# A change to a kernel

A Trainium2 kernel in raw Bass for eight cores. Each change is traced through the code before it is run; then its result is given, and at the end why.

## The inputs

From the reference program:

~~~python
D_MODEL = 1024
BATCH = 16
SEQ = 2048
DEPTH = 1
DEC_BATCH = 2
DEC_SEQ = 8192
HEAD_DIM = 64
N_Q_HEADS = 8
N_KV_HEADS = 2
GQA_GROUP = N_Q_HEADS // N_KV_HEADS
ATTN_WIDTH = N_Q_HEADS * HEAD_DIM
KV_WIDTH = N_KV_HEADS * HEAD_DIM
WINDOW = 128
BLOCK = 128
ROPE_THETA = 500000.0
ROT_DIM = HEAD_DIM // 4
N_FOURIER_GROUPS = 4
FOURIER_GROUP_WIDTH = 128
FOURIER_WIDTH = N_FOURIER_GROUPS * FOURIER_GROUP_WIDTH
N_BRANCHES = 2
IN_WIDTH = ATTN_WIDTH + 2 * KV_WIDTH + FOURIER_WIDTH + N_BRANCHES * D_MODEL
SPLITS = [ATTN_WIDTH, ATTN_WIDTH + KV_WIDTH, ATTN_WIDTH + 2 * KV_WIDTH,
          ATTN_WIDTH + 2 * KV_WIDTH + FOURIER_WIDTH]
D_FF = 4 * D_MODEL
N_META = 16
META_PAD = BLOCK - N_META
RMS_EPS = 1e-6
NEG_INF = -1e30
def setup_inputs(seed: int = 0) -> dict:
    key = jax.random.key(seed)
    ks = jax.random.split(key, 16)
    nrm = lambda k, shape, s: jax.random.normal(k, shape, jnp.float32) * s
    return {
        "x_prompt": nrm(ks[0], (BATCH, SEQ, D_MODEL), 1.0),
        "x_sample": nrm(ks[1], (DEC_BATCH, DEC_SEQ, D_MODEL), 1.0),
        "meta_tokens": nrm(ks[2], (N_META, D_MODEL), 1.0),
        "norm_mix_g": 1.0 + nrm(ks[3], (DEPTH, D_MODEL), 0.02),
        "w_in": nrm(ks[4], (DEPTH, D_MODEL, IN_WIDTH), D_MODEL ** -0.5),
        "b_gate": nrm(ks[5], (DEPTH, N_BRANCHES * D_MODEL), 0.1),
        "attn_sink": nrm(ks[6], (DEPTH, N_Q_HEADS), 0.5),
        "w_attn_out": nrm(ks[7], (DEPTH, ATTN_WIDTH, D_MODEL), ATTN_WIDTH ** -0.5),
        "w_fourier": nrm(ks[8], (DEPTH, FOURIER_WIDTH, D_MODEL), FOURIER_WIDTH ** -0.5),
        "w_out": nrm(ks[9], (DEPTH, D_MODEL, D_MODEL), D_MODEL ** -0.5),
        "norm_mlp_g": 1.0 + nrm(ks[10], (DEPTH, D_MODEL), 0.02),
        "w_mlp_up": nrm(ks[11], (DEPTH, D_MODEL, D_FF), D_MODEL ** -0.5),
        "w_mlp_down": nrm(ks[12], (DEPTH, D_FF, D_MODEL), D_FF ** -0.5),
        "norm_final_g": 1.0 + nrm(ks[13], (D_MODEL,), 0.02),
    }
~~~

## The kernel

This version passes the check below. Parts that the changes do not touch are left out, as marked.

~~~python
import numpy as np
import concourse.bass as bass
import concourse.mybir as mybir
from contextlib import ExitStack
from concourse.bass_utils import run_bass_kernel_spmd
F32 = mybir.dt.float32
BF16 = mybir.dt.bfloat16
AF = mybir.ActivationFunctionType
ALU = mybir.AluOpType
D = 1024
SEQ = 2048
DSEQ = 8192
NMETA = 16
LP = SEQ + NMETA
LS = DSEQ + NMETA
# ... lines 16 to 42 stand in the diff
    ang = (pos.astype(np.float32)[None, :] * inv[:, None]).astype(np.float32)
    c = np.cos(ang).astype(np.float32)
    s = np.sin(ang).astype(np.float32)
# ... lines 46 to 48 left out
def _consts(core):
    r = core % 4
    ident = np.eye(128, dtype=np.float32)
# ... lines 52 to 60 left out
    for j in range(8):
        c0 = 64 * (1 - j % 2)
        vones[:, j, c0:c0 + 64] = own[:, j:j + 1]
    pj = np.arange(128)[:, None]
    pi = np.arange(128)[None, :]
    mp = (pi <= pj).astype(np.float32)
    mn = (pj <= pi).astype(np.float32)
    masks = np.stack([mp, mn, mp * (1.0 if r > 0 else 0.0), mn * (1.0 if r < 3 else 0.0)], axis=1)
# ... lines 69 to 76 stand in the diff
    return {
# ... lines 78 to 84 stand in the diff
        self.sem = es.enter_context(nc.semaphore("s_" + name))
        self.step = step
        self.base = 0
    def after(self, i):
        return self.base + self.step * (i + 1)
    def close(self, n):
        self.base += self.step * n
class Bank:
    def __init__(self, nc, es, name, shape, dtype):
        self.tile = nc.alloc_psum_tensor(name, shape, dtype)
        self.full = es.enter_context(nc.semaphore("s_full_" + name))
        self.free = es.enter_context(nc.semaphore("s_free_" + name))
        self.uses = 0
class Psum:
    def __init__(self):
        self.book = {}
        self.turn = {}
# ... lines 102 to 109 left out
    def at(self, key):
        return self.book[key]
class Arena:
    def __init__(self, nc, base, end):
        self.nc, self.base, self.end, self.cur, self.n = nc, base, end, base, 0
    def alloc(self, shape, dtype):
        nbytes = int(np.prod(shape[1:])) * (4 if dtype == F32 else 2)
        nbytes = (nbytes + 63) // 64 * 64
        off = self.cur
        self.cur += nbytes
        assert self.cur <= self.end, ("SBUF arena overflow", self.cur, self.end)
        self.n += 1
        return self.nc.alloc_sbuf_tensor_at("sb%d_%d" % (self.base, self.n), list(shape), dtype, offset=off)
    def sub(self):
        return Arena(self.nc, self.cur, self.end)
def build_program():
    nc = bass.Bass("TRN2", target_bir_lowering=False)
    es = ExitStack()
    def din(name, shape):
        return nc.dram_tensor(name, list(shape), F32, kind="ExternalInput").ap()
    def scratch(name, shape):
        return nc.dram_tensor(name, list(shape), BF16).ap()
    xp = din("xp", [2, SEQ, D])
    xsr = din("xsr", [LS, D])
    meta = din("meta", [128, D])
# ... lines 135 to 143 left out
    w_up = din("w_up", [16, 128, 2048])
# ... lines 145 to 148 left out
    c_ident = din("c_ident", [128, 128])
    c_perm = din("c_perm", [128, 128])
    c_own = din("c_own", [128, 8])
# ... lines 152 to 169 stand in the diff
    V_scr = scratch("V_scr", [3, 18, 128, 192])
    fT_scr = scratch("fT_scr", [3, 4, 128, 4, 512])
    A = Arena(nc, SB_BASE, SB_END)
# ... lines 173 to 175 left out
    ident = A.alloc([128, 128], BF16)
# ... lines 177 to 183 left out
    W0 = A.sub()
    Wg = A.alloc([128, 8, 2048], BF16)
    Wao = A.alloc([128, 4, D], BF16)
    W1 = A.sub()
    Wout = A.alloc([128, 8, D], BF16)
    R3 = A.sub()
    Wqkv = A.alloc([128, 8, 768], BF16)
    Wu = A.alloc([128, 8, 512], BF16)
# ... lines 192 to 199 stand in the diff
    xst = [A.alloc([128, D], F32) for _ in range(4)]
    xns = [A.alloc([128, D], BF16) for _ in range(3)]
    xnTs = [A.alloc([128, 8, 128], BF16) for _ in range(3)]
    uss = [A.alloc([128, 512], BF16) for _ in range(3)]
    Vs = [A.alloc([128, 192], BF16) for _ in range(3)]
    kraws = [A.alloc([128, 128], BF16) for _ in range(2)]
    qraws = [A.alloc([128, 512], BF16) for _ in range(2)]
# ... lines 207 to 225 stand in the diff
    banks = [Bank(nc, es, "ps%d" % i, [128, 512], F32) for i in range(8)]
    RT1, RM1, RF = ("t1", banks[0:2]), ("m1", banks[2:6]), ("f1", banks[6:8])
    RALL = ("all", banks)
    RG, RAF, RO, RT2 = ("g", banks[0:4]), ("af", banks[4:8]), ("o", banks[0:4]), ("t2", banks[4:8])
    RUP4, RUP, RN, RS, RDN = ("u4", banks[0:4]), ("u", banks[0:2]), ("n", banks[2:6]), ("s", banks[6:8]), ("d", banks[0:4])
    PS = Psum()
    def sig(name, step=1):
        return Sig(nc, es, name, step)
    def slots(name, n):
        return [sig("%s%d" % (name, i), 16) for i in range(n)]
    S_cpool, S_csp, S_sink = sig("c_pool"), sig("c_sp"), sig("sink")
    S_wg, S_wao, S_wf, S_wout, S_wup, S_wdn = [sig(n) for n in ("wg", "wao", "wf", "wout", "wup", "wdn")]
# ... lines 238 to 251 stand in the diff
    S_ssq2, S_sq2, S_rs2, S_xn2 = [sig(n) for n in ("ssq2", "sq2", "rs2", "xn2")]
    S_mask, S_pv, S_rcp, S_den = [sig(n) for n in ("mask", "pv", "rcp", "den")]
    S_merge, S_sqr, S_fin, S_vw = [sig(n) for n in ("merge", "sqr", "fin", "vw")]
    def filled(e, key):
        b, u = PS.at(key)
        e.wait_ge(b.full, u + 1)
    def freed(e, key):
        b, u = PS.at(key)
        e.wait_ge(b.free, u + 1)
    def take(e, ring, key):
        b, u = PS.take(ring, key)
        if u:
            e.wait_ge(b.free, u)
        return b
# ... lines 266 to 282 stand in the diff
    has_k = [i for i, t in enumerate(tiles) if t["kvb"] is not None]
    has_ks = [i for i in has_k if tiles[i]["kvb"] != 18]
    has_q = [i for i, t in enumerate(tiles) if t["qt"] is not None]
    ui, ki, kj, qi = [{i: n for n, i in enumerate(l)} for l in (has_u, has_k, has_ks, has_q)]
    uo, n_uo = {}, [0, 0, 0]
    for i in has_u:
        for (sq, dst) in tiles[i]["uto"]:
            uo[(i, sq)] = n_uo[sq]
# ... lines 291 to 319 stand in the diff
    def stat(i, c):
        j = (i % 8) * 3 + c
        return stat_t[:, j:j + 1]
    def stored(e, slot, m):
        s_ = slot[m % len(slot)]
# ... lines 325 to 361 stand in the diff
            def transposed(i):
                n = tiles[i]["n"]
                e.wait_ge(S_xn.sem, S_xn.after(i))
                for hf in range(2):
                    b = take(e, RT1, ("T", i, hf))
                    for k in range(4):
                        kt = hf * 4 + k
                        ins = e.matmul(b.tile[:, k * 128:k * 128 + n], lhsT=xns[i % 3][0:n, kt * 128:(kt + 1) * 128],
                                       rhs=ident[0:n, 0:n], start=True, stop=True)
                    ins.then_inc(b.full, 1)
            def product_u(i):
                nu, xnT = tiles[i]["nu"], xnTs[i % 3]
                for hf in range(2):
                    freed(e, ("T", i, hf))
                if i in ui:
                    b = take(e, RM1, ("u", i))
                    for kt in range(8):
                        ins = e.matmul(b.tile[0:nu, :], lhsT=xnT[:, kt, 0:nu], rhs=Wu[:, kt, :],
                                       start=(kt == 0), stop=(kt == 7))
                    ins.then_inc(b.full, 1)
            def products_qkv(i):
# ... lines 383 to 390 left out
                if i in ki:
# ... lines 392 to 395 left out
                    for kt in range(8):
                        ins = e.matmul(b.tile[:, 128:128 + nu], lhsT=Wqkv[:, kt, 512:640], rhs=xnT[:, kt, 0:nu],
                                       start=(kt == 0), stop=(kt == 7))
                    ins.then_inc(b.full, 1)
            def permuted(i):
                nu = tiles[i]["nu"]
                if i in ki:
                    b, u = PS.at(("vk", i))
                    e.wait_ge(S_kc.sem, S_kc.after(ki[i]))
                    e.matmul(b.tile[:, 256:256 + nu], lhsT=perm[:], rhs=kraws[ki[i] % 2][:, 0:nu],
                             start=True, stop=True).then_inc(S_kp.sem, 1)
                if i in qi:
                    b = take(e, RM1, ("qp", i))
                    e.wait_ge(S_qraw.sem, S_qraw.after(qi[i]))
# ... lines 410 to 434 stand in the diff
                for g in range(4):
                    ins = e.matmul(b.tile[:, g * 128:(g + 1) * 128], lhsT=wut[:, g, kt * 128:(kt + 1) * 128],
                                   rhs=csf[:, :], start=True, stop=True)
                ins.then_inc(b.full, 1)
            e.wait_ge(S_cpool.sem, 16 * N_CPOOL)
# ... lines 440 to 461 left out
        def _(e):
            def load_x(i):
                if i >= 4:
                    e.wait_ge(S_xn.sem, S_xn.after(i - 4))
                e.dma_start(out=xst[i % 4][0:tiles[i]["n"], :], in_=tiles[i]["src"]).then_inc(S_x[i % 4].sem, 16)
            def load_tables(k):
                if k >= 2:
                    j = has_k[(k - 1) * TAB_GROUP - 1]
                    freed(e, ("vk", j))
                    freed(e, ("qp", max(q for q in has_q if q <= j)))
                for (tab, src) in ((ctL, c_rc), (stL, c_rs)):
# ... lines 473 to 504 stand in the diff
            e.dma_start(out=g1b[:], in_=g1[0:1, :].partition_broadcast(128)).then_inc(S_g1.sem, 16)
            for i in range(3):
                load_x(i)
            e.wait_ge(S_tabz.sem, S_tabz.after(0))
# ... lines 509 to 516 left out
            for i in range(N + 3):
# ... lines 518 to 525 left out
                    e.dma_start(out=xnT_scr[tiles[j]["qt"], :, :], in_=xnTs[j % 3][:].rearrange("p a b -> p (a b)")
                                ).then_inc(S_xo[qi[j] % 3].sem, 16)
# ... lines 528 to 530 left out
                    e.dma_start(out=V_scr[tiles[j]["sq"], tiles[j]["kvb"], :, :],
                                in_=Vs[kj[j] % 3][:, :]).then_inc(S_vo[kj[j] % 3].sem, 16)
                if i == ends[2] + 3:
# ... lines 534 to 540 stand in the diff
                around(F, m)
# ... lines 542 to 548 stand in the diff
                n = tiles[i]["n"]
                e.wait_ge(S_x[i % 4].sem, S_x[i % 4].after(i // 4))
# ... lines 551 to 555 left out
            def half_transposed(i):
                n = tiles[i]["n"]
                b, u = PS.at(("T", i, 0))
                e.wait_ge(b.full, u + 1)
# ... lines 560 to 567 left out
                nu = tiles[j]["nu"]
# ... lines 569 to 573 left out
                        for (sq, dst) in tiles[o]["uto"]:
                            stored(e, S_uo[sq], uo[(o, sq)])
                    e.activation(out=uss[ui[j] % 3][0:nu, :], in_=b.tile[0:nu, :], func=AF.Copy).then_inc(b.free, 1)
            def copies_qkv(j):
                nu = tiles[j]["nu"]
                if j in qi:
# ... lines 580 to 583 left out
                    e.activation(out=qraws[qi[j] % 2][:, :], in_=b.tile[:, :], func=AF.Copy).then_inc(S_qraw.sem, 1)
                if j in ki:
                    b, u = PS.at(("vk", j))
                    e.wait_ge(b.full, u + 1)
# ... lines 588 to 592 left out
                    if ki[j] >= 2:
                        e.wait_ge(S_kp.sem, S_kp.after(ki[j] - 2))
                    e.activation(out=kraws[ki[j] % 2][:, 0:nu], in_=b.tile[:, 128:128 + nu],
                                 func=AF.Copy).then_inc(S_kraw.sem, 1)
            def fourier(steps):
                for (F, m) in steps:
                    if m % 2 == 0:
# ... lines 600 to 610 stand in the diff
                    statistics(i + 2)
                if i < N:
# ... lines 613 to 624 left out
        def _(e):
# ... lines 626 to 649 left out
                n = tiles[i]["nu"]
# ... lines 651 to 675 left out
            def sines(i):
                n = tiles[i]["nu"]
                if i in ki:
# ... lines 679 to 684 left out
                    e.tensor_tensor(out=kt2[:, 0:n], in0=b.tile[:, 256:256 + n], in1=sn[:, c0:c0 + n],
                                    op=ALU.mult).then_inc(b.free, 1)
                if i in qi:
                    m = qi[i]
                    b, u = PS.at(("qp", i))
                    e.wait_ge(b.full, u + 1)
                    if m:
                        e.wait_ge(S_qrope.sem, S_qrope.after(m - 1))
                    e.tensor_tensor(out=qt2[:].rearrange("p (g q) -> p g q", g=4),
                                    in0=b.tile[:, :].rearrange("p (g q) -> p g q", g=4),
                                    in1=bass.AP(sn, c0, [[WTAB, 128], [0, 4], [1, 128]]),
                                    op=ALU.mult).then_inc(b.free, 1)
# ... lines 697 to 700 left out
            e.wait_ge(S_g1.sem, S_g1.after(0))
            e.tensor_scalar(out=g1b[:], in0=g1b[:], scalar1=float(np.sqrt(D)), scalar2=None,
# ... lines 703 to 708 stand in the diff
                if i < N:
                    half_transposed(i)
                fourier(place.get((i, 0), []))
                if i == ends[2] + 2:
                    e.wait_ge(S_csp.sem, 16 * N_CSP)
# ... lines 714 to 727 left out
        def _(e):
            def store_u(j):
                if j in ui:
# ... lines 731 to 739 stand in the diff
                if j not in kj:
                    e.tensor_tensor(out=kmP[0:64, 0:16], in0=kt1[m % 2][0:64, 0:nu], in1=kt2[0:64, 0:nu],
                                    op=ALU.add).then_inc(S_km.sem, 1)
                    e.wait_ge(S_km.sem, S_km.after(0))
                    e.tensor_tensor(out=kmP[64:128, 16:32], in0=kt1[m % 2][64:128, 0:nu],
                                    in1=kt2[64:128, 0:nu], op=ALU.add).then_inc(S_krope.sem, 1)
# ... lines 746 to 753 left out
                kc = tiles[j]["kvb"] * 128
                e.dma_start(out=kT_scr[tiles[j]["sq"], :, kc:kc + 128], in_=kTs[c % 2][:, :]).then_inc(S_ko[c % 2].sem, 16)
            def rope_q(j):
# ... lines 757 to 763 left out
                e.dma_start(out=qT_scr[tiles[j]["qt"], :, :], in_=qTs[m % 2][:, :]).then_inc(S_qo[m % 2].sem, 16)
            def fold(i):
                k = (i - 20) // 3
                if (i - 20) % 3 == 0:
                    if k:
                        e.wait_ge(S_wf.sem, k)
                    e.dma_start(out=wfa[:, :], in_=w_fa[k * 128:(k + 1) * 128, :]).then_inc(S_wfl.sem, 16)
                    e.dma_start(out=wfb[:, :], in_=w_fb[k * 128:(k + 1) * 128, :]).then_inc(S_wfl.sem, 16)
                if (i - 20) % 3 == 2:
                    e.wait_ge(S_wfl.sem, S_wfl.after(2 * k + 1))
                    e.tensor_tensor(out=Wf[:, k, :], in0=wfb[:, :], in1=wfa[:, :],
                                    op=ALU.add if k < 2 else ALU.subtract).then_inc(S_wf.sem, 1)
            def load_late(k):
                if k < 8:
# ... lines 778 to 783 stand in the diff
            for k in range(2):
# ... lines 785 to 791 stand in the diff
            e.dma_start(out=VmP[:].rearrange("p a b -> p (a b)"), in_=c_vones[:, :]).then_inc(S_cpool.sem, 16)
# ... lines 793 to 798 stand in the diff
            for i in range(N + 3):
                if 0 <= i - 1 < N:
                    store_u(i - 1)
                if i - 2 in ki:
                    rope_k(i - 2)
                if i - 2 in qi:
# ... lines 805 to 823 stand in the diff
            for k in range(2):
                stored(e, S_ko, len(has_ks) - 1 - k)
# ... lines 826 to 1305 left out
def kernel(x_prompt, x_sample, meta_tokens, norm_mix_g, w_in, b_gate, attn_sink, w_attn_out, w_fourier, w_out,
# ... lines 1307 to 1311 left out
    f = lambda a: np.ascontiguousarray(np.asarray(a, dtype=np.float32))
    x_prompt, x_sample = f(x_prompt), f(x_sample)
# ... lines 1314 to 1325 stand in the diff
    w_ao = np.ascontiguousarray(f(w_attn_out[0]).reshape(2, 4, 64, D).transpose(1, 0, 2, 3).reshape(512, D))
    shared = {
        "meta": f(np.tile(np.asarray(meta_tokens), (8, 1))), "w_qkv": w_qkv, "w_g": f(w_in[0][:, 1280:3328]), "b_gate": f(np.asarray(b_gate[0]).reshape(16, 128).T),
# ... lines 1329 to 1337 left out
    for c in range(8):
        r, sq = c % 4, c // 4
        m = dict(shared)
        m["xp"] = np.ascontiguousarray(x_prompt[2 * c:2 * c + 2])
        whole = np.concatenate([f(meta_tokens), x_sample[sq]], axis=0)
# ... lines 1343 to 1349 left out
        r, sq = c % 4, c // 4
# ... lines 1351 to 1353 left out
~~~

## The check

Each version is built for the chip and then run in the instruction-level simulator with its race detector on. The run must end, and the outputs must be finite and agree with the reference within bounds. A version can fail by a data race, a semaphore race, a deadlock, NaN or inf, wrong values, a read of memory that it has not written, or a refusal by the build. The simulator fills memory that was never written with NaN and refuses most reads of bytes that still belong to an earlier tile.

## Change 1, to the kernel above

~~~diff
--- before.py
+++ after.py
@@ -16,27 +16,27 @@
 DFF = 4096
 EPS = 1e-6
 THETA = 500000.0
-NA_P, NB_P, NBO_P = 24, 86, 86
-NA_S, NB_S, NBO_S = 76, 108, 27
+NA_P, NB_P, NBO_P = 86, 24, 24
+NA_S, NB_S, NBO_S = 108, 76, 20
+KA_P, KA_S = NA_P // 2 + 1, NA_S // 2 + 1
 OWN = 2048
 HALO = 128
 TAB_GROUP, TAB_TILES = 6, 54
 SB_BASE = 17408
 SB_END = 229376 - 64
 def _fourier_tables(L, Na, Nb, Nbo, kstart, n0):
-    na = np.arange(Na, dtype=np.int64)[:, None]
-    ja = np.arange(Na, dtype=np.int64)[None, :]
-    m = (na * (kstart + ja)) % Na
-    ang = 2 * np.pi * m / Na
-    c, s = np.cos(ang), np.sin(ang)
-    fa = np.concatenate([c, -s, -s, -c], axis=1) / np.sqrt(Na)
-    nb = np.arange(Nb, dtype=np.int64)[:, None, None]
-    kk = kstart + np.arange(Na, dtype=np.int64)[None, :, None] + Na * np.arange(Nbo, dtype=np.int64)[None, None, :]
+    Ka = Na // 2 + 1
+    ja = np.concatenate([[0, Na // 2], np.arange(1, Na // 2, dtype=np.int64)])
+    ang = 2 * np.pi * ((np.arange(Na, dtype=np.int64)[:, None] * ja[None, :]) % Na) / Na
+    fa = np.stack([np.cos(ang), -np.sin(ang)], axis=2).reshape(Na, 2 * Ka) / np.sqrt(Na)
+    nb = np.arange(Nb, dtype=np.int64)[:, None, None, None]
+    row = np.stack([ja, Na - ja], axis=1)[None, :, :, None]
+    kk = kstart + row + Na * np.arange(Nbo, dtype=np.int64)[None, None, None, :]
     phi = 2 * np.pi * (((nb + n0) * kk) % L) / L
-    tr = np.cos(phi) / np.sqrt(Nb)
-    ti = np.sin(phi) / np.sqrt(Nb)
-    tb = np.stack([tr, ti, -tr], axis=2)
-    return fa.astype(np.float32), np.ascontiguousarray(tb.reshape(Nb, -1)).astype(np.float32)
+    c, s = np.cos(phi) / np.sqrt(Nb), np.sin(phi) / np.sqrt(Nb)
+    sg = np.array([1.0, -1.0])[None, None, :, None]
+    tb = np.stack([np.stack([c, s], axis=2), np.stack([s * sg, -c * sg], axis=2)], axis=2)
+    return fa.astype(np.float32), tb.astype(np.float32)
 def _rope_tables(pos):
     half = 8
     inv = (np.float32(THETA) ** (-np.arange(half, dtype=np.float32) / np.float32(half))).astype(np.float32)
@@ -69,8 +69,13 @@
     ch = np.arange(128)
     ang = 2 * np.pi * ((ch[:, None] * ch[None, :]) % 128) / 128
     cs = np.concatenate([np.cos(ang)[:, 0:64], np.sin(ang)[:, 1:64], np.cos(ang)[:, 64:65]], axis=1) / np.sqrt(128.0)
-    fa_p, tb_p = _fourier_tables(LP, NA_P, NB_P, NBO_P, NMETA, 0)
-    fa_s, tb_s = _fourier_tables(LS, NA_S, NB_S, NBO_S, NMETA + OWN * r, NMETA + OWN * r)
+    fa_p, tb_p = _fourier_tables(LP, NA_P, NB_P, NBO_P, 0, 0)
+    tb_p = np.ascontiguousarray(tb_p.transpose(2, 0, 1, 3, 4, 5)).reshape(2 * NB_P, -1)
+    own0 = NMETA + OWN * r
+    fa_s, tb_s = _fourier_tables(LS, NA_S, NB_S, NBO_S, own0 // NA_S * NA_S, own0)
+    tb_s = np.ascontiguousarray(tb_s).reshape(NB_S, -1)
+    msel = np.zeros((128, 4, 128), np.float32)
+    msel[:, (own0 % NA_S) // 4 - 1, :] = ident
     lead = np.arange(NMETA + OWN * r - HALO, NMETA + OWN * r + OWN + HALO)
     rc, rs = _rope_tables(np.concatenate([lead, np.arange(128), NMETA + np.arange(SEQ), NMETA + np.arange(SEQ),
                                           np.zeros(128 * (TAB_TILES - 51), np.int64)]))
@@ -78,7 +83,7 @@
         "c_ident": ident, "c_perm": perm, "c_own": own, "c_vones": np.ascontiguousarray(vones.reshape(128, 1024)),
         "c_masks": np.ascontiguousarray(masks.reshape(128, 512)).astype(np.float32),
         "c_cs": cs.astype(np.float32), "c_fa_p": fa_p, "c_tb_p": tb_p, "c_fa_s": fa_s, "c_tb_s": tb_s,
-        "c_rc": rc, "c_rs": rs,
+        "c_rc": rc, "c_rs": rs, "c_msel": msel.reshape(128, 512),
     }
 class Sig:
     def __init__(self, nc, es, name, step=1):
@@ -152,18 +157,21 @@
     c_vones = din("c_vones", [128, 1024])
     c_masks = din("c_masks", [128, 512])
     c_cs = din("c_cs", [128, 128])
-    c_fa_p = din("c_fa_p", [NA_P, 4 * NA_P])
-    c_tb_p = din("c_tb_p", [NB_P, NA_P * 3 * NBO_P])
-    c_fa_s = din("c_fa_s", [NA_S, 4 * NA_S])
-    c_tb_s = din("c_tb_s", [NB_S, NA_S * 3 * NBO_S])
+    c_fa_p = din("c_fa_p", [NA_P, 2 * KA_P])
+    c_tb_p = din("c_tb_p", [2 * NB_P, KA_P * 4 * NBO_P])
+    c_fa_s = din("c_fa_s", [NA_S, 2 * KA_S])
+    c_tb_s = din("c_tb_s", [NB_S, KA_S * 8 * NBO_S])
+    c_msel = din("c_msel", [128, 512])
     c_rc = din("c_rc", [16, TAB_TILES * 128])
     c_rs = din("c_rs", [16, TAB_TILES * 128])
     yp = nc.dram_tensor("yp", [2, SEQ, D], F32, kind="ExternalOutput").ap()
     ys = nc.dram_tensor("ys", [OWN, D], F32, kind="ExternalOutput").ap()
     wup_bf = scratch("wup_bf", [16, 128, 2048])
     wdn_bf = scratch("wdn_bf", [16, 128, 2048])
-    u_p = scratch("u_p", [2, 4, LP, 128])
-    u_s = scratch("u_s", [4, LS, 128])
+    u_p = scratch("u_p", [2, LP, 512])
+    u_s = scratch("u_s", [LS, 512])
+    y_p = scratch("y_p", [2, 2 * KA_P, NB_P, 512])
+    y_s = scratch("y_s", [2 * KA_S, NB_S, 512])
     xnT_scr = scratch("xnT_scr", [48, 128, D])
     qT_scr = scratch("qT_scr", [48, 128, 512])
     kT_scr = scratch("kT_scr", [3, 128, 18 * 128])
@@ -192,8 +200,9 @@
     g1b = A.alloc([128, D], F32)
     perm = A.alloc([128, 128], BF16)
     own = A.alloc([128, 8], F32)
-    fa_p = A.alloc([128, 4 * NA_P], BF16)
-    fa_s = A.alloc([128, 4 * NA_S], BF16)
+    fa_p = A.alloc([128, 2 * KA_P], BF16)
+    fa_s = A.alloc([128, 2 * KA_S], BF16)
+    msel = A.alloc([128, 4, 128], BF16)
     WTAB = TAB_GROUP * 128
     ctL = [A.alloc([128, WTAB], F32) for _ in range(2)]
     stL = [A.alloc([128, WTAB], F32) for _ in range(2)]
@@ -207,19 +216,23 @@
     kt1, kt2 = [A.alloc([128, 128], F32) for _ in range(2)], A.alloc([128, 128], F32)
     qt1, qt2 = [A.alloc([128, 512], F32) for _ in range(2)], A.alloc([128, 512], F32)
     kTs = [A.alloc([128, 128], BF16) for _ in range(2)]
+    KC_P, KC_S = 8, 5
+    FW = OWN + NA_S + 8
+    TB_p = A.alloc([128, KA_P, 2, 2, NBO_P], BF16)
     F0 = A.sub()
-    ug = A.alloc([128, 128, 128], BF16)
-    fT_s = A.alloc([128, LP], BF16)
-    F0 = A.sub()
-    TB_p = A.alloc([128, NA_P, 3, NBO_P], BF16)
-    TB_s = F0.alloc([128, NA_S, 3, NBO_S], BF16)
-    F0 = Arena(nc, F0.base - 32768 - 4160, F0.base - 4160 - 5120)
+    Yb_p = [A.alloc([128, KC_P, 512], BF16) for _ in range(2)]
+    frame = A.alloc([128, 4, FW], BF16)
+    fsp = A.alloc([128, FW], BF16)
+    souts = [A.alloc([128, 512], BF16) for _ in range(2)]
+    TB_s = W0.alloc([128, KA_S, 2, 2, 2, NBO_S], BF16)
+    Yb_s = [W0.alloc([128, 2 * KC_S, 512], BF16) for _ in range(2)]
+    assert W0.cur <= W1.base
+    ucs = [nc.alloc_sbuf_tensor_at("uc%d" % k, [128, 4, 512], BF16, offset=F0.base + 8192 + 4096 * k) for k in range(2)]
     wut = F0.alloc([128, 4, D], F32)
     csf = F0.alloc([128, 128], F32)
     wfa, wfb = F0.alloc([128, D], F32), F0.alloc([128, D], F32)
-    Y_s = W0.alloc([128, 128, 2 * NA_S], BF16)
-    assert W0.cur <= W1.base
-    Y_p = W1.alloc([128, 128, 2 * NA_P], BF16)
+    assert F0.cur <= A.cur
+    yas = [W1.alloc([128, 4, 512], BF16) for _ in range(3)]
     junk = W1.alloc([128, D], BF16)
     qTs = [W1.alloc([128, 512], BF16) for _ in range(2)]
     assert W1.cur <= R3.base
@@ -238,14 +251,15 @@
     S_zero, S_sexp, S_vz = [sig(n) for n in ("zero", "sexp", "vz")]
     S_wul, S_wfl = sig("wu_in", 16), sig("wf_in", 16)
     V_WG, V_WAO, V_WF, V_WOUT, V_WUP, V_WDN = 8 * 16, 4 * 16, 4, 8 * 16, 16 * 16, 16 * 16
-    N_CPOOL, N_CSP = 7, 4
+    N_CPOOL, N_CSP = 8, 4
     S_x, S_ssq, S_sq, S_rs, S_xn = slots("x_in", 4), sig("ssq"), sig("sq"), sig("rs"), sig("xn")
     S_kraw, S_qraw, S_krope, S_qrope, S_km = [sig(n) for n in ("kraw", "qraw", "krope", "qrope", "km")]
     S_uo = [slots("u%d_out" % s, 3) for s in range(3)]
     S_xo, S_vo, S_ko, S_qo = slots("xnT_out", 3), slots("v_out", 3), slots("k_out", 2), slots("q_out", 2)
-    S_tab, S_tabz, S_vset, S_tb = slots("tab", 2), sig("tabz"), sig("vset"), sig("tb", 16)
-    S_ug, S_fo, S_g1, S_g1s, S_kp = sig("ug_in", 16), sig("f_out", 16), sig("g1_in", 16), sig("g1s"), sig("kp")
-    S_kc, S_ugz = sig("kc"), sig("ugz")
+    S_tab, S_tabz, S_vset, S_tb = slots("tab", 2), sig("tabz"), sig("vset"), slots("tb", 2)
+    S_g1, S_g1s, S_kp, S_kc = sig("g1_in", 16), sig("g1s"), sig("kp"), sig("kc")
+    S_uc, S_ya, S_ybs, S_ybp = slots("uc_in", 2), slots("ya_out", 3), slots("ybs_in", 2), slots("ybp_in", 2)
+    S_fo, S_so = slots("f_out", 2), slots("so_out", 2)
     S_xh, S_yo = slots("xh_in", 4), slots("y_out", 4)
     S_xnl, S_fl, S_ql = slots("xnT_in", 2), sig("fT_in", 16), sig("qkv_in", 16)
     S_up, S_dn, S_dnu = slots("up_in", 3), slots("dn_in", 4), sig("dn_used")
@@ -266,17 +280,17 @@
     tiles = [dict(sq=2, src=xsr[LS - HALO:LS, :], n=128, nu=128, uto=[], kvb=0, qt=None)]
     for j in range(64):
         tiles.append(dict(sq=2, src=xsr[j * 128:(j + 1) * 128, :], n=128, nu=128,
-                          uto=[(2, u_s[:, j * 128:(j + 1) * 128, :])], kvb=j + 1 if j < 17 else None,
+                          uto=[(2, u_s[j * 128:(j + 1) * 128, :])], kvb=j + 1 if j < 17 else None,
                           qt=32 + j if j < 16 else None))
-    tiles.append(dict(sq=2, src=xsr[DSEQ:LS, :], n=16, nu=16, uto=[(2, u_s[:, DSEQ:LS, :])], kvb=None, qt=None))
-    tiles.append(dict(sq=0, src=meta[:, :], n=128, nu=NMETA, uto=[(s, u_p[s, :, 0:NMETA, :]) for s in range(2)], kvb=18,
+    tiles.append(dict(sq=2, src=xsr[DSEQ:LS, :], n=16, nu=16, uto=[(2, u_s[DSEQ:LS, :])], kvb=None, qt=None))
+    tiles.append(dict(sq=0, src=meta[:, :], n=128, nu=NMETA, uto=[(s, u_p[s, 0:NMETA, :]) for s in range(2)], kvb=18,
                       qt=None))
     ends = [None, None, 65]
     for s in range(2):
         for j in range(16):
             r0 = NMETA + j * 128
             tiles.append(dict(sq=s, src=xp[s, j * 128:(j + 1) * 128, :], n=128, nu=128,
-                              uto=[(s, u_p[s, :, r0:r0 + 128, :])], kvb=j, qt=s * 16 + j))
+                              uto=[(s, u_p[s, r0:r0 + 128, :])], kvb=j, qt=s * 16 + j))
         ends[s] = len(tiles) - 1
     N = len(tiles)
     has_u = [i for i, t in enumerate(tiles) if t["uto"]]
@@ -291,29 +305,38 @@
             n_uo[sq] += 1
     tab_at = {has_k[(k - 1) * TAB_GROUP - 1] + 3: k for k in range(2, (len(has_k) + TAB_GROUP - 1) // TAB_GROUP)}
     class Fourier:
-        def __init__(self, tag, sq, na, nb, nbo, fa, tb, ug, y, u_src):
-            self.tag, self.sq, self.na, self.nb, self.nbo, self.fa, self.tb = tag, sq, na, nb, nbo, fa, tb
-            self.ug, self.y, self.u_src = ug, y, u_src
-            self.a_n, self.b_n = 512 // (2 * na), 512 // nbo
-            self.parts = [(0, na)] if na < 64 else [(0, 64), (64, na)]
-            self.steps = []
-            for g in range(4):
-                for (kind, total, size) in (("A", 128, self.a_n), ("B", na, self.b_n)):
-                    for c in range(0, total, size):
-                        self.steps.append((kind, g, c, min(size, total - c), len(self.steps)))
+        def __init__(self, tag, sq, na, nb, nbo, kc, fa, tb, yb, u_src, y_scr, c0, q0):
+            self.tag, self.sq, self.na, self.nb, self.nbo, self.fa, self.tb, self.yb = tag, sq, na, nb, nbo, fa, tb, yb
+            self.u_src, self.y_scr, self.c0, self.q0 = u_src, y_scr, c0, q0
+            self.ka = na // 2 + 1
+            self.long = sq == 2
+            nq = -(-(self.ka - 2) // kc)
+            self.cuts = [0] + [2 + (self.ka - 2) * q // nq for q in range(nq + 1)]
+            self.nq, self.nc = nq + 1, nb // 4
+            self.steps = [("A", j, 0) for j in range(nb)] + [("B", q, g) for q in range(nq) for g in range(5)]
+            if self.long:
+                self.steps += [("C", g, t) for g in range(5) for t in range(4)]
+            self.number = {s: m for m, s in enumerate(self.steps)}
         def key(self, k):
-            kind, g, c, n, m = self.steps[k]
-            return (self.tag, kind, g, c)
-        def last(self, kind, g):
-            return max(m for (kd, gg, c, n, m) in self.steps if kd == kind and gg == g)
-    FS = Fourier("fs", 2, NA_S, NB_S, NBO_S, fa_s, TB_s, ug, Y_s, u_s)
-    FP = [Fourier("fp%d" % s, s, NA_P, NB_P, NBO_P, fa_p, TB_p, ug, Y_p, u_p[s]) for s in range(2)]
+            return (self.tag,) + self.steps[k]
+        def last(self, kind):
+            return max(m for m, s in enumerate(self.steps) if s[0] == kind)
+    FS = Fourier("fs", 2, NA_S, NB_S, NBO_S, KC_S, fa_s, TB_s, Yb_s, u_s, y_s, 0, 0)
+    FP = [Fourier("fp%d" % s, s, NA_P, NB_P, NBO_P, KC_P, fa_p, TB_p, Yb_p, u_p[s], y_p[s],
+                  NB_S // 4 + s * (NB_P // 4), s * (1 - (2 - KA_P) // KC_P)) for s in range(2)]
     order_f = [FS, FP[0], FP[1]]
     place = {}
-    for (F, i0, i1) in ((FS, ends[2] + 4, ends[0] + 4), (FP[0], ends[0] + 5, N + 2)):
+    i_m = ends[0] + 7
+    for (F, i0, i1) in ((FS, ends[2] + 4, i_m), (FP[0], i_m, N + 2)):
         where = [(i, q) for i in range(i0, i1) for q in range(4)]
-        for m in range(len(F.steps)):
-            place.setdefault(where[m * len(where) // len(F.steps)], []).append((F, m))
+        slots_f = []
+        for m, s in enumerate(F.steps):
+            if m and s[0] != F.steps[m - 1][0]:
+                slots_f += [None] * (12 if F.long else 8)
+            slots_f.append(m)
+        for k, m in enumerate(slots_f):
+            if m is not None:
+                place.setdefault(where[k * len(where) // len(slots_f)], []).append((F, m))
     in_tail = [(FP[1], m) for m in range(len(FP[1].steps))]
     def steps_at(i):
         return [x for q in range(4) for x in place.get((i, q), [])]
@@ -325,37 +348,47 @@
         e.wait_ge(s_.sem, s_.after(m // len(slot)))
     def read_by_pe(e, i):
         filled(e, ("vk" if i in ki else "u", i))
-    def evacuated(e, F, kind, g):
-        m = F.last(kind, g)
+    def evacuated(e, F, m):
         for k in (m - 1, m):
             freed(e, F.key(k))
-    def group_no(F, g):
-        return order_f.index(F) * 4 + g
-    def loads_before(F, g):
-        done = 0
-        for H in order_f:
-            for gg in range(4):
-                done += len(H.parts)
-                if H is F and gg == g:
-                    return done
     def evacuate(e, F, m, copy):
-        kind, g, c, n, _ = F.steps[m]
+        kind, j, g = F.steps[m]
         b, u = PS.at(F.key(m))
         if kind == "A":
-            if c < 2 * F.a_n:
-                if g:
-                    filled(e, F.key(F.last("B", g - 1)))
+            k = F.c0 + j // 4
+            if k >= 3:
+                stored(e, S_ya, k - 3)
+            dst, src = yas[k % 3][0:2 * F.ka, j % 4, :], b.tile[0:2 * F.ka, :]
+        elif kind == "B":
+            if j == 0 and g < 2:
+                if F is FP[0]:
+                    filled(e, FS.key(FS.last("C")))
                 elif F is FP[1]:
-                    filled(e, FP[0].key(FP[0].last("B", 3)))
-            dst = F.y[0:F.nb, c:c + n, :]
-            src = b.tile[0:F.nb, 0:n * 2 * F.na].rearrange("p (a b) -> p a b", b=2 * F.na)
+                    e.wait_ge(S_fo[0].sem, 16 * 5)
+            k0, n, rows = F.cuts[j], F.cuts[j + 1] - F.cuts[j], 128 if g < 4 else 4
+            tile_, row, at = (frame, 4 * FW, g * FW) if g < 4 else (fsp, FW, 0)
+            if j == 0:
+                dst = bass.AP(tile_, at, [[row, rows], [F.na, F.nbo], [F.na // 2, 2]])
+                src = b.tile[0:rows, 0:2 * F.nbo].rearrange("p (a b) -> p b a", b=F.nbo)
+            else:
+                f0 = k0 - 1
+                dst = bass.AP(tile_, at + f0, [[row, rows], [F.na - 2 * f0 - n + 1, 2], [F.na, F.nbo], [1, n]])
+                src = b.tile[0:rows, 0:2 * n * F.nbo].rearrange("p (h a b) -> p h b a", h=2, b=F.nbo)
         else:
-            if c < 2 * F.b_n and group_no(F, g):
-                e.wait_ge(S_fo.sem, S_fo.after(group_no(F, g) - 1))
-            dst = fT_s[:, 0:F.nbo * F.na].rearrange("p (b a) -> p b a", a=F.na)[:, :, c:c + n]
-            src = b.tile[:, 0:n * F.nbo].rearrange("p (a b) -> p b a", b=F.nbo)
+            k = F.number[("C", j, g)] - F.number[("C", 0, 0)]
+            if k >= 2:
+                stored(e, S_so, k - 2)
+            rows = 128 if j < 4 else 4
+            dst, src = souts[k % 2][0:rows, :], b.tile[0:rows, :]
         e.wait_ge(b.full, u + 1)
         copy(dst, src).then_inc(b.free, 1)
+    def folded_u(e, kt, copy):
+        b, u = PS.at(("wu", kt))
+        e.wait_ge(b.full, u + 1)
+        src = b.tile[:, :].rearrange("p (g c) -> p g c", g=4)
+        copy(Wu[:, kt, 0:256].rearrange("p (g c) -> p g c", g=4), src[:, :, 0:64])
+        copy(Wu[:, kt, 256:508].rearrange("p (g c) -> p g c", g=4), src[:, :, 64:127])
+        copy(Wu[:, kt, 508:512].rearrange("p (g c) -> p g c", g=4), src[:, :, 127:128]).then_inc(b.free, 1)
     with nc.Block() as block:
         @block.tensor
         def _(e):
@@ -410,25 +443,47 @@
                     e.matmul(b.tile[:, :], lhsT=perm[:], rhs=qraws[qi[i] % 2][:, :],
                              start=True, stop=True).then_inc(b.full, 1)
             def fourier(F, m, ring):
-                kind, g, c, n, _ = F.steps[m]
+                kind, j, g = F.steps[m]
                 b = take(e, ring, F.key(m))
-                if kind == "A" and c == 0:
-                    e.wait_ge(S_ug.sem, S_ug.after(loads_before(F, g) - 1))
-                if kind == "B" and c == 0:
-                    evacuated(e, F, "A", g)
+                if kind == "A":
+                    k = F.c0 + j // 4
+                    if j % 4 == 0:
+                        e.wait_ge(S_uc[k % 2].sem, S_uc[k % 2].after(k // 2))
+                    e.matmul(b.tile[0:2 * F.ka, :], lhsT=F.fa[0:F.na, 0:2 * F.ka], rhs=ucs[k % 2][0:F.na, j % 4, :],
+                             start=True, stop=True).then_inc(b.full, 1)
+                elif kind == "B":
+                    if j == 0 and g == 0:
+                        t_ = S_tb[0 if F.long else 1]
+                        e.wait_ge(t_.sem, t_.after(0))
+                    k = F.q0 + j
                     if g == 0:
-                        e.wait_ge(S_tb.sem, S_tb.after(0 if F is FS else 1))
-                for j in range(n):
-                    if kind == "A":
-                        turned = 2 * F.na if (g >= 2 and (c + j) % 64 == 63) else 0
-                        ins = e.matmul(b.tile[:, j * 2 * F.na:(j + 1) * 2 * F.na], lhsT=F.ug[0:F.na, :, c + j],
-                                       rhs=F.fa[0:F.na, turned:turned + 2 * F.na], start=True, stop=True)
-                    else:
-                        for cc in range(2):
-                            ins = e.matmul(b.tile[:, j * F.nbo:(j + 1) * F.nbo], lhsT=F.y[0:F.nb, :, cc * F.na + c + j],
-                                           rhs=F.tb[0:F.nb, c + j, cc + (1 if g >= 2 else 0), :],
-                                           start=(cc == 0), stop=(cc == 1))
-                ins.then_inc(b.full, 1)
+                        if F.long:
+                            e.wait_ge(S_ybs[k % 2].sem, S_ybs[k % 2].after(k // 2))
+                        else:
+                            e.wait_ge(S_ybp[k % 2].sem, S_ybp[k % 2].after(k // 2 * 2 + 1))
+                    k0, n, rows = F.cuts[j], F.cuts[j + 1] - F.cuts[j], 128 if g < 4 else 4
+                    c0, kind_ = (g * 128, g // 2) if g < 4 else (508, 0)
+                    for i in range(n):
+                        h = 1 if j == 0 else 2
+                        out = bass.AP(b.tile, i * F.nbo, [[512, rows], [(2 * n - 1 - 2 * i) * F.nbo, h], [1, F.nbo]])
+                        if F.long:
+                            for ri in range(2):
+                                ins = e.matmul(out, lhsT=F.yb[k % 2][0:F.nb, 2 * i + ri, c0:c0 + rows],
+                                               rhs=F.tb[0:F.nb, k0 + i, ri, kind_, 0:h, :], start=(ri == 0), stop=(ri == 1))
+                        else:
+                            ins = e.matmul(out, lhsT=F.yb[k % 2][0:2 * F.nb, i, c0:c0 + rows],
+                                           rhs=F.tb[0:2 * F.nb, k0 + i, kind_, 0:h, :], start=True, stop=True)
+                    ins.then_inc(b.full, 1)
+                else:
+                    if j == 0 and g == 0:
+                        evacuated(e, F, F.last("B"))
+                    rows, src, at = (128, frame, j * FW) if j < 4 else (4, fsp, 0)
+                    row = 4 * FW if j < 4 else FW
+                    for s_ in range(4):
+                        ins = e.matmul(b.tile[0:rows, :], lhsT=msel[0:rows, s_, 0:rows],
+                                       rhs=bass.AP(src, at + 4 * (s_ + 1) + g * 512, [[row, rows], [1, 512]]),
+                                       start=(s_ == 0), stop=(s_ == 3))
+                    ins.then_inc(b.full, 1)
             e.wait_ge(S_wul.sem, S_wul.after(4))
             for kt in range(8):
                 b = take(e, RALL, ("wu", kt))
@@ -473,32 +528,65 @@
                     for b0 in (0, 64):
                         e.dma_start(out=tab[k % 2][b0:b0 + 16, :], in_=src[:, k * WTAB:(k + 1) * WTAB]
                                     ).then_inc(S_tab[k % 2].sem, 16)
-            def load_u(F, g):
-                for (p0, p1) in F.parts:
-                    e.dma_start(out=F.ug[p0:p1, 0:F.nb, :].rearrange("p b c -> p (b c)"),
-                                in_=F.u_src[g, p0 * F.nb:p1 * F.nb, :].rearrange("(na nb) c -> na (nb c)", nb=F.nb)
-                                ).then_inc(S_ug.sem, 16)
+            def load_u(F, j):
+                k = F.c0 + j
+                e.dma_start(out=ucs[k % 2][0:F.na, :, :].rearrange("p b c -> p (b c)"),
+                            in_=F.u_src.rearrange("(na nb) c -> na (nb c)", nb=F.nb)[:, j * 2048:(j + 1) * 2048]
+                            ).then_inc(S_uc[k % 2].sem, 16)
+            def load_y(F, j):
+                k, k0, n = F.q0 + j, F.cuts[j], F.cuts[j + 1] - F.cuts[j]
+                if F.long:
+                    e.dma_start(out=F.yb[k % 2][0:F.nb, 0:2 * n, :],
+                                in_=F.y_scr[2 * k0:2 * (k0 + n), :, :].rearrange("m b c -> b m c")
+                                ).then_inc(S_ybs[k % 2].sem, 16)
+                else:
+                    for ri in range(2):
+                        e.dma_start(out=F.yb[k % 2][ri * F.nb:(ri + 1) * F.nb, 0:n, :],
+                                    in_=F.y_scr.rearrange("(k r) b c -> r b k c", r=2)[ri, :, k0:k0 + n, :]
+                                    ).then_inc(S_ybp[k % 2].sem, 16)
             def first_u(F):
                 for k in range(3):
                     stored(e, S_uo[F.sq], n_uo[F.sq] - 1 - k)
                 if F is FS:
                     e.wait_ge(S_wf.sem, V_WF)
-                    e.wait_ge(S_ugz.sem, 1)
                 else:
                     H = order_f[order_f.index(F) - 1]
-                    filled(e, H.key(H.last("A", 3)))
-                load_u(F, 0)
+                    filled(e, H.key(H.last("A" if H is FS else "B")))
+                for j in range(2):
+                    load_u(F, j)
             def around(F, m):
-                kind, g, c, n, _ = F.steps[m]
-                if m != F.last(kind, g):
-                    return
-                if kind == "A" and g < 3:
-                    filled(e, F.key(m))
-                    load_u(F, g + 1)
-                if kind == "B":
-                    evacuated(e, F, "B", g)
-                    e.dma_start(out=fT_scr[F.sq, :, :, g, :].rearrange("s p c -> p s c"),
-                                in_=fT_s[:, 0:OWN].rearrange("p (s c) -> p s c", s=4)).then_inc(S_fo.sem, 16)
+                kind, j, g = F.steps[m]
+                if kind == "A" and j % 4 == 3:
+                    c = j // 4
+                    if c + 2 < F.nc:
+                        filled(e, F.key(m))
+                        load_u(F, c + 2)
+                    evacuated(e, F, m)
+                    k = F.c0 + c
+                    e.dma_start(out=F.y_scr[:, 4 * c:4 * c + 4, :].rearrange("m b c -> m (b c)"),
+                                in_=yas[k % 3][0:2 * F.ka, :, :].rearrange("m b c -> m (b c)")).then_inc(S_ya[k % 3].sem, 16)
+                    if c == F.nc - 1:
+                        for d in range(3):
+                            stored(e, S_ya, k - d)
+                        for q in range(2):
+                            load_y(F, q)
+                elif kind == "B":
+                    if g == 4 and j + 2 < F.nq:
+                        filled(e, F.key(m))
+                        load_y(F, j + 2)
+                    if m == F.last("B") and not F.long:
+                        evacuated(e, F, m)
+                        for gg in range(5):
+                            r0, r1 = ((0, 128), (0, 128), (0, 128), (0, 124), (124, 128))[gg]
+                            src = frame[0:r1, gg, NMETA:LP] if gg < 4 else fsp[0:4, NMETA:LP]
+                            e.dma_start(out=fT_scr[F.sq, :, r0:r1, min(gg, 3), :].rearrange("s p c -> p s c"),
+                                        in_=src.rearrange("p (s c) -> p s c", s=4)).then_inc(S_fo[F.sq].sem, 16)
+                elif kind == "C":
+                    k = F.number[("C", j, g)] - F.number[("C", 0, 0)]
+                    freed(e, F.key(m))
+                    r0, r1 = ((0, 128), (0, 128), (0, 128), (0, 124), (124, 128))[j]
+                    e.dma_start(out=fT_scr[2, g, r0:r1, min(j, 3), :], in_=souts[k % 2][0:r1 - r0, :]
+                                ).then_inc(S_so[k % 2].sem, 16)
             e.dma_start(out=csf[:], in_=c_cs[:, :]).then_inc(S_wul.sem, 16)
             for g in range(4):
                 e.dma_start(out=wut[:, g, :], in_=w_ut[g * 128:(g + 1) * 128, :]).then_inc(S_wul.sem, 16)
@@ -534,7 +622,7 @@
                     first_u(FS)
                 for (F, m) in steps_at(i):
                     around(F, m)
-                if i == ends[0] + 4:
+                if i == i_m - 1:
                     first_u(FP[0])
             first_u(FP[1])
             for (F, m) in in_tail:
@@ -542,7 +630,10 @@
             for (slot, m) in ((S_xo, len(has_q)), (S_vo, len(has_ks))):
                 for k in range(3):
                     stored(e, slot, m - 1 - k)
-            e.wait_ge(S_fo.sem, S_fo.after(11))
+            for s_ in S_fo:
+                e.wait_ge(s_.sem, 16 * 5)
+            for k in range(2):
+                stored(e, S_so, 19 - k)
         @block.scalar
         def _(e):
             def statistics(i):
@@ -600,11 +691,8 @@
                         evacuate(e, F, m, lambda dst, src: e.activation(out=dst, in_=src, func=AF.Copy))
             statistics(0)
             statistics(1)
-            for kt in range(8):
-                b, u = PS.at(("wu", kt))
-                e.wait_ge(b.full, u + 1)
-                e.activation(out=Wu[:, kt, :].rearrange("p (t g c) -> p t g c", t=2, g=4),
-                             in_=b.tile[:, :].rearrange("p (g t c) -> p t g c", t=2, g=4), func=AF.Copy).then_inc(b.free, 1)
+            for kt in range(0, 8, 2):
+                folded_u(e, kt, lambda dst, src: e.activation(out=dst, in_=src, func=AF.Copy))
             e.wait_ge(S_vset.sem, S_vset.after(0))
             for i in range(N + 2):
                 if i + 2 < N:
@@ -703,6 +791,8 @@
                             op0=ALU.mult).then_inc(S_g1s.sem, 1)
             e.wait_ge(S_g1s.sem, 1)
             normalized(0)
+            for kt in range(1, 8, 2):
+                folded_u(e, kt, lambda dst, src: e.tensor_copy(out=dst, in_=src))
             for i in range(N + 2):
                 if i + 1 < N:
                     normalized(i + 1)
@@ -731,9 +821,7 @@
                     nu = tiles[j]["nu"]
                     freed(e, ("u", j))
                     for (sq, dst) in tiles[j]["uto"]:
-                        e.dma_start(out=dst.rearrange("a n c -> n a c"),
-                                    in_=uss[ui[j] % 3][0:nu, :].rearrange("p (a c) -> p a c", a=4)
-                                    ).then_inc(S_uo[sq][uo[(j, sq)] % 3].sem, 16)
+                        e.dma_start(out=dst, in_=uss[ui[j] % 3][0:nu, :]).then_inc(S_uo[sq][uo[(j, sq)] % 3].sem, 16)
             def rope_k(j):
                 m, nu = ki[j], tiles[j]["nu"]
                 freed(e, ("vk", j))
@@ -778,6 +866,9 @@
                     e.dma_start(out=Wg[:, k, :], in_=w_g[k * 128:(k + 1) * 128, :]).then_inc(S_wg.sem, 16)
                 elif k < 12:
                     e.dma_start(out=Wao[:, k - 8, :], in_=w_ao[(k - 8) * 128:(k - 7) * 128, :]).then_inc(S_wao.sem, 16)
+            def cast_up(k):
+                e.dma_start(out=wup_bf[k, :, :].rearrange("p (a b) -> p a b", b=1024),
+                            in_=w_up[k, :, :].rearrange("p (a b) -> p a b", b=1024)).then_inc(S_wup.sem, 16)
             e.dma_start(out=ident[:], in_=c_ident[:, :]).then_inc(S_cpool.sem, 16)
             e.dma_start(out=Wqkv[:].rearrange("p a b -> p (a b)"), in_=w_qkv[:, :]).then_inc(S_cpool.sem, 16)
             e.dma_start(out=perm[:], in_=c_perm[:, :]).then_inc(S_cpool.sem, 16)
@@ -785,7 +876,6 @@
                 e.memset(ctL[k][:], 1.0)
                 ins = e.memset(stL[k][:], 0.0)
             ins.then_inc(S_tabz.sem, 1)
-            e.memset(ug[:, NB_S:128, :], 0.0).then_inc(S_ugz.sem, 1)
             for k in range(3):
                 ins = e.memset(Vs[k][:, :], 1.0)
             ins.then_inc(S_vset.sem, 1)
@@ -793,6 +883,7 @@
             e.dma_start(out=masks[:].rearrange("p a b -> p (a b)"), in_=c_masks[:, :]).then_inc(S_cpool.sem, 16)
             e.dma_start(out=fa_p[0:NA_P, :], in_=c_fa_p[:, :]).then_inc(S_cpool.sem, 16)
             e.dma_start(out=fa_s[0:NA_S, :], in_=c_fa_s[:, :]).then_inc(S_cpool.sem, 16)
+            e.dma_start(out=msel[:].rearrange("p a b -> p (a b)"), in_=c_msel[:, :]).then_inc(S_cpool.sem, 16)
             e.memset(sinkb[:], 0.0).then_inc(S_zero.sem, 1)
             e.memset(kmP[:], 0.0).then_inc(S_vz.sem, 1)
             late = 0
@@ -805,19 +896,25 @@
                     rope_q(i - 2)
                 if 20 <= i < 32:
                     fold(i)
+                if i == 36:
+                    e.wait_ge(S_wf.sem, V_WF)
+                    e.memset(frame[:], 0.0)
+                    e.memset(fsp[:], 0.0)
                 if i == 40:
-                    e.dma_start(out=TB_s[0:NB_S].rearrange("p a b c -> p (a b c)"), in_=c_tb_s[:, :]).then_inc(S_tb.sem, 16)
-                if i >= ends[0] + 5 and late < 13:
+                    e.dma_start(out=TB_s[0:NB_S].rearrange("p a b c d e -> p (a b c d e)"), in_=c_tb_s[:, :]
+                                ).then_inc(S_tb[0].sem, 16)
+                if i == 44:
+                    e.dma_start(out=TB_p[0:2 * NB_P].rearrange("p a b c d -> p (a b c d)"), in_=c_tb_p[:, :]
+                                ).then_inc(S_tb[1].sem, 16)
+                if 8 <= i < 56 and i % 3 == 2:
+                    cast_up((i - 8) // 3)
+                if i >= i_m and late < 12:
                     if late == 0:
-                        filled(e, FS.key(FS.last("B", 3)))
-                        e.dma_start(out=TB_p[0:NB_P].rearrange("p a b c -> p (a b c)"), in_=c_tb_p[:, :]).then_inc(S_tb.sem, 16)
-                    else:
-                        load_late(late - 1)
-                    late += 1
-            assert late == 13
-            for k in range(16):
-                e.dma_start(out=wup_bf[k, :, :].rearrange("p (a b) -> p a b", b=1024),
-                            in_=w_up[k, :, :].rearrange("p (a b) -> p a b", b=1024)).then_inc(S_wup.sem, 16)
+                        filled(e, FS.key(FS.last("B")))
+                    for _ in range(2):
+                        load_late(late)
+                        late += 1
+            assert late == 12
             for sq in range(3):
                 for k in range(3):
                     stored(e, S_uo[sq], n_uo[sq] - 1 - k)
@@ -1314,12 +1411,12 @@
     wf = f(w_fourier[0])
     wfa, wfb = np.zeros((512, D), np.float32), np.zeros((512, D), np.float32)
     for g in range(4):
-        a0, b0, c0 = g * 64, 256 + g * 64, g * 128
+        a0, b0, c0 = g * 64, 256 + g * 63, g * 128
         wfa[a0:a0 + 64] = wf[c0:c0 + 64]
         wfb[a0 + 1:a0 + 64] = wf[c0 + 127:c0 + 64:-1]
         wfa[b0:b0 + 63] = wf[c0 + 1:c0 + 64]
         wfb[b0:b0 + 63] = wf[c0 + 127:c0 + 64:-1]
-        wfb[b0 + 63] = wf[c0 + 64]
+        wfb[508 + g] = wf[c0 + 64]
     wi = f(w_in[0])
     w_qkv = np.concatenate([wi[:, 0:512].reshape(D, 2, 4, 64).transpose(0, 2, 1, 3).reshape(D, 512), wi[:, 512:768]], axis=1)
     w_qkv = np.ascontiguousarray(w_qkv.reshape(8, 128, 768).transpose(1, 0, 2).reshape(128, 6144))
~~~

### Trace

**Step 1, hunks in order.**
- Constants: prompt factors 86 x 24, sample 108 x 76, KA = 44 and 55. `_fourier_tables` now gives half spectra.
- `_consts`: new `tb_p`, `tb_s`, `msel`.
- DRAM: `u_*` rows become 512 wide; `y_p`, `y_s` are new.
- SBUF: `fa`, `msel`, `TB_p`, `Yb_p`, `frame`, `fsp`, `souts`; `TB_s` and `Yb_s` in W0; `ucs` laid over F0; `yas` in W1.
- Semaphores: `S_uc`, `S_ya`, `S_ybs`, `S_ybp`, `S_fo`, `S_so`, two `S_tb`; `S_ug`, `S_ugz` removed.
- Tiles: `uto` slices. `Fourier`: steps A, B, C, with `cuts`, `nq`, placement.
- `evacuate`, `folded_u`, PE `fourier`, SP `load_u`/`load_y`/`around`, final SP waits.
- ACT and DVE share the `wu` copies. Pool: whole-row u stores, frame memsets, table loads, `cast_up`, paired `load_late`.
- Host: `wfa`/`wfb` order.

**Step 2, tables.** Is `kstart` a multiple of Na? Prompt 0; sample `own0 // NA_S * NA_S`. Remainders of 16, 2064, 4112, 6160 by 108 are 16, 12, 8, 4, so `msel` picks 3, 2, 1, 0, and C reads at `4 * (s_ + 1)`: 16, 12, 8, 4. The last column is 16 + 1536 + 512 = 2064, inside FW = 2164. Real part yr·c + yi·s, and the mirrored row flips yi, which is `sg`. Kind 1 gives s and -c, as the old `[ti, -tr]`. This agrees.

**Step 3, channel order.** `folded_u` writes 0:256 cosines, 256:508 sines, 508:512 the four cosine-64 columns. The host uses `256 + g * 63` and `508 + g`; the last sine row is 507. Step B with g = 4 takes `c0 = 508`, kind 0, and rows 124:128 come from `fsp`. Closed.

**Step 4, folded_u.** Could PE read Wu early? ACT and DVE run their copies before their later half transposes, and `product_u` waits `freed(("T", i, hf))` for both halves. Half 0 is freed on ACT; the other's body is left out, but DVE calls it after its copies. The one increment per bank is on the third copy, and the Trainium skill (PSUM page) calls the ScalarE and VectorE queues strict FIFO.

**Step 5, aliases at F0.** `Yb_p` occupies 0..16384, `frame` 16384..33728; `uc0` and `uc1` occupy 8192..16384, which is `Yb_p[1]`. `wut` occupies 0..16384, `csf` 16384..16896, `wfa`/`wfb` to 25088. The memset waits `S_wf` = V_WF, and the `freed(("u", j))` before it comes after PE's `wu` matmuls. `first_u(FP[1])` waits the last B of FP[0], so PE's reads of `Yb_p[1]` are over. Space: new pieces 48576 + 1024 + 448 = 50048 bytes, old 49344 + 832 = 50176, so the arena shrinks.

**Step 6, stage A.** FS has chunks k = 0..18, FP[0] 19..24, FP[1] 25..30. Slot k % 2 waits `after(k // 2)`: k = 0 wants 16, k = 19 (slot 1) wants 160, its tenth load; correct. `load_u(c + 2)` follows `filled` of chunk c's last step. `yas` waits `stored(S_ya, k - 3)`. The last chunk waits k, k-1, k-2 before `load_y`, so the y scratch is complete.

**Step 7, stage B trips.** For FS, ka - 2 = 53 and `nq = 11`. `cuts` is `[0]` plus `range(nq + 1)`, that is 0, 2, 6, ..., 50, 55: thirteen edges, twelve chunks. `self.nq = nq + 1` = 12. Does `steps` run twelve?
`[("B", q, g) for q in range(nq) for g in range(5)]`
It uses the local `nq`, so q = 0..10. Chunk 11 (cuts 50..55) has no step. For FP, nq = 6, edges 0, 2, 9, ..., 37, 44: seven chunks, steps for six; 37..44 is never computed. `q0` for FP[1] is 1 - (-42 // 8) = 7, confirming seven intended.

**Step 8, value consequence.** For FS the rows f = 49..53 and 55..59 of every 108 stay as `e.memset(frame[:], 0.0)` left them. For FP, rows 36..42 and 44..50 of every 86 keep older frame contents, finite. Roughly a tenth or more of the Fourier output is therefore wrong on every schedule, without NaN.

**Step 9, the unread load.** `around` uses the other count: `if g == 4 and j + 2 < F.nq: load_y(F, j + 2)`. At j = 9, 11 < 12, so chunk 11 is loaded into `Yb_s[1]`, the sixth load of `S_ybs[1]`. PE's waits there are k = 1, 3, 5, 7, 9, the last at 80; nothing printed waits for 96. Is the landing ordered before W0 is reused? Pool does `filled(e, FS.key(FS.last("B")))`, which is chunk 10, then `load_late`. Chunk 10 waited on `S_ybs[0]` only.

Bytes: `TB_s` is 55·8·20·2 = 17600; `Yb_s[0]` 17600..27840, `Yb_s[1]` 27840..38080. n = 5 fills all 10240 bytes. `Wg[:, 6, :]` lies at 24576..28672, `Wg[:, 7, :]` to 32768, then `Wao`. The SP load and the Pool casts of Wg write the same bytes, likely with no semaphore between them. The DMA page of the Trainium skill says only the completion semaphore orders DMAs. This is likely an unordered write pair.

**Step 10, the same in FP.** FP[0] loads chunk 6 into `Yb_p[0]` (k = 6); PE's last wait on that slot is for k = 4. FP[1] later loads k = 8 into `Yb_p[0]` without the earlier landing having been waited for. It is an unordered pair, both DMAs issued from SP.

**Step 11, remaining places.** Frame hand-overs: FP[0] waits FS's last C, FP[1] waits `S_fo[0]` at 80. The frame memset has no increment of its own, but later Pool additions raise `S_qrope`, which DVE waits for before its rope products; PE and ACT follow through bank semaphores. B columns: 2·7·24 = 336 fit one bank, and each accumulating pair closes before the next start. FP[0]'s A and B evacuations alternate by m, and waiting m-1 and m covers both engines. Late loads: 6 iterations from i = 89, range to 101, so the assertion holds.

**Step 12, weighing.** Two effects follow from one line: missing columns, seen only when outputs are compared, and a load that nobody waits for whose bytes are rewritten by Wg and Wao during the run. Both are present on every schedule; the race detector would meet the second while the run is still going. The forecast is a data race on `Yb_s[1]` against `Wg`, with wrong values as the alternative should the detector let it go.

Verdict before the run: it fails with a data race (chance of passing: 3 in 100).

### Result

The version failed with a data race.

~~~text
RaceCondition: Single-core race (core 0)
WRITE(sb17408_56_98) without proper synchronization with prior op WRITE(sb17408_56_98) that updates s_ybp_in0 to 112, but this WRITE only waited on s_ybp_in0 >= 96. Both are SDMA packets (numbered per (queue, engine) ring, over the whole run, in the order their producers registered them): prior is packets on HWDGE queue of SP (qSPDynamicHW) engines 0,1,2,3,4,5,6,7,8,9,10,11 (#338 on engine 0); current is packets on HWDGE queue of SP (qSPDynamicHW) engines 0,1,2,3,4,5,6,7,8,9,10,11 (#360 on engine 0): same ring (engine 0), but no packet from #338 up to (not including) #360 carries DMB or WB, an [cut]
Prior Instruction I-7137 :  SP DMACopy out=[dt.bfloat16@sb17408_56_98_set:[[4096, 24], [512, 7], [1, 512]]] in=[dt.bfloat16@y_p_set+909312:[[512, 24], [24576, 7], [1, 512]]] queue=qSPDynamicHW mode=Copy oob_is_err=True cce_op=AluOpType.bypass single_packet=False ant_dge_precooked=True  update:S[s_ybp_in0]+=16
Current Instruction I-7185 :  SP DMACopy out=[dt.bfloat16@sb17408_56_98_set:[[4096, 24], [512, 7], [1, 512]]] in=[dt.bfloat16@y_p_set+1130496:[[512, 24], [24576, 7], [1, 512]]] queue=qSPDynamicHW mode=Copy oob_is_err=True cce_op=AluOpType.bypass single_packet=False ant_dge_precooked=True  update:S[s_ybp_in0]+=16
~~~

## Trying a fix

Steps 7 and 10 found this: `range(nq)` omits B chunk 6. The prior write, I-7137, starts at 909312 = 37 · 24576 and raises `s_ybp_in0` to 112. The current one, I-7185, is FP[1]'s k = 8 load; the wait behind it stops at 96. The steps must use `self.nq`.

~~~diff
--- before.py
+++ after.py
@@ -314,5 +314,5 @@
             self.cuts = [0] + [2 + (self.ka - 2) * q // nq for q in range(nq + 1)]
             self.nq, self.nc = nq + 1, nb // 4
-            self.steps = [("A", j, 0) for j in range(nb)] + [("B", q, g) for q in range(nq) for g in range(5)]
+            self.steps = [("A", j, 0) for j in range(nb)] + [("B", q, g) for q in range(self.nq) for g in range(5)]
             if self.long:
                 self.steps += [("C", g, t) for g in range(5) for t in range(4)]
~~~

PE now waits for `s_ybp_in0` >= 128 before FP[0]'s chunk 6, and `first_u(FP[1])` waits for that chunk's last product, so k = 8 follows both landings. FS chunk 11 gets its wait for 96 too. Columns 49 to 59 of 108 and 36 to 50 of 86 are computed. Widths of 5 and 7 fit bank and buffers. The risks are shifted placement and parity of steps, and a fault in left-out lines or later phases that the race hid. Chance of passing: 83 in 100.

The patched version passed the check.

The run confirms that the one-word patch removes the reported race and that the outputs agree with the reference; the patched version was not run on a chip. It cures the fault and gives up no part of the change.

"Columns 49 to 59 of 108 and 36 to 50 of 86 are computed" is wide by two: columns 54 and 43 were already computed in chunk 0. The risk named for left-out lines did not show.

## Why change 1 failed

The DMA page of the Trainium skill gives the rule: writes of two DMAs are not ordered by sharing a ring; the wait for the first one's full completion count orders them. Before the change every `ug` load had such a wait, because PE waited on `S_ug` for the total from `loads_before`, which counted the same parts that `load_u` issued.

On a chip the columns of the missing chunk would be wrong regardless, and the page permits the writes to finish out of order (not run).

The trace in hindsight. Step 7 decided it, with step 8 giving the value side; step 10 names the reported pair exactly, down to k = 6, k = 8 and `Yb_p[0]`.

Step 12 is false where it says "The forecast is a data race on `Yb_s[1]` against `Wg`": the message names two SP writes of `Yb_p[0]`.

Step 9's arithmetic recounts (17600, 27840, 38080, sixth load to 96), but its "no semaphore between them" is not confirmed: no report names that pair, though it likely came earlier in the run. Later increments on the same SDMA engines may order it; that stays open.

Step 11's account of `S_qrope` rests on left-out lines of `rope_q`. The second fault, the uncomputed columns of steps 7 and 8, is gone from the patched version by the same edit.

To carry over. When a change splits work into chunks, compare the bound of the loop that consumes them with the bound of the loop that loads them; a load that nobody waits for is unordered with the next write of its slot, unless another wait happens to cover its landing.
